# A change to a kernel

A Trainium2 kernel in raw Bass. Each change is traced through the code before it is run; then its result is given, and at the end why.

## The inputs

From the reference program:

~~~python
D_MODEL = 1024
BATCH = 1
SEQ = 256
DEPTH = 1
PLE_DIM = 256
MIX_WIDTH = D_MODEL
HG_WIDTH = D_MODEL // 2
HG_HEADS = 4
HG_DK = HG_WIDTH // HG_HEADS
HG_DV = HG_WIDTH // HG_HEADS
HG_CHUNK = 64
SB_WIDTH = MIX_WIDTH - HG_WIDTH
SB_HEADS = 8
SB_DH = SB_WIDTH // SB_HEADS
SB_BLOCK = 128
D_FF = -(-8 * D_MODEL // (3 * 256)) * 256
IN_COLS = 4 * HG_WIDTH + 3 * SB_WIDTH
EPS = 1e-6
D_MIX = D_MODEL
D_LRU = D_MIX // 2
LRU_HEADS = 8
LRU_HEAD_DIM = D_LRU // LRU_HEADS
CONV_WIDTH = 4
LRU_C = 8.0
D_GLA = D_MIX - D_LRU
GLA_HEADS = 4
GLA_DV = D_GLA // GLA_HEADS
GLA_DK = GLA_DV // 2
GLA_GATE_RANK = 16
GLA_GATE_NORM = 16.0
GLA_CHUNK = 64
N_GROUPS = 4
EXPERTS_PER_GROUP = 8
N_EXPERTS = N_GROUPS * EXPERTS_PER_GROUP
TOP_K = 2
D_EXPERT = D_MODEL // 2
MOE_BLOCK = 256
D_IN_PROJ = 2 * D_LRU + 2 * GLA_HEADS * GLA_DK + 2 * D_GLA + GLA_GATE_RANK
_drawn_inputs = setup_inputs
def setup_inputs(seed=0):
    out = dict(first_inputs(seed))
    for name, value in second_inputs(seed + 1).items():
        if name != "x":
            out[name + "_2"] = value
    return out
def setup_inputs(seed=0):
    import zlib
    import numpy as np
    out = dict(_drawn_inputs(seed))
    spreads = {}
    factors = {'conv_b_2': 3.393,
     'lru_br_2': 23.312,
     'lru_bi_2': 7.56,
     'gla_ba_2': 8.0,
     'b_coarse_2': 28.581,
     'b_fine_2': 8.0}
    for name, (base, spread) in spreads.items():
        noise = np.random.default_rng([zlib.crc32(name.encode()), seed]).standard_normal(out[name].shape)
        drawn = base * np.exp(spread * noise) if base else spread * noise
        out[name] = __import__('jax').numpy.asarray(drawn.astype(out[name].dtype))
    for name, factor in factors.items():
        out[name] = (out[name] * factor).astype(out[name].dtype)
    return out
~~~

## The kernel

This version passes the check below. Parts that the changes do not touch are left out, as marked.

~~~python
from contextlib import ExitStack
import concourse.bass as bass
from concourse import mybir
F32 = mybir.dt.float32
F32R = mybir.dt.float32r
I32 = mybir.dt.int32
U32 = mybir.dt.uint32
ALU = mybir.AluOpType
ACT = mybir.ActivationFunctionType
AX = mybir.AxisListType
P = 128
EPS = 1e-6
SQRT_2_OVER_PI = 0.7978845608028654
GELU_CUBIC = 0.044715
NEG_BIG = -1.0e30
def build_program(nc, d, out):
    T, D = d["x"].shape[1:]
    KT = D // P
    TT = T // P
# ... lines 20 to 23 left out
    HW = d["hg_out_norm"].shape[1]
    HT = HW // P
    HG_HEADS = HT
    SB_DH = 64
    SB_HEADS = HW // SB_DH
    SCALE_SB = float(SB_DH) ** -0.5
    GLA_HEADS, GLA_DK = 4, 64
    GLA_QT = GLA_HEADS * GLA_DK // P
    GLA_CHUNK = 64
# ... lines 33 to 43 left out
    CH = 2048
    assert (T, D, DE, NE) == (256, 1024, 512, 32) and HW == 512
    ctx = ExitStack()
    with ctx:
        def sb(name, shape, dt=F32):
            return ctx.enter_context(nc.sbuf_tensor(name, shape, dt))
        shared, outs = {}, 0
        for n, (norm, tiles) in enumerate((("n1", KT), ("nhg", HT), ("nsb", HT), ("npost", KT),
                                           ("nffn", KT), ("nfpost", KT), ("nmix2", KT),
                                           ("nffn2", KT))):
            for part in ("ss", "rms", "rinv"):
                shared[f"{norm}_{part}"] = (f"norm_{part}", n)
# ... lines 56 to 69 left out
        for n, layer in enumerate(("proj1", "wout1", "ffn", "pgate", "proj2", "wout2")):
            for part in ("hi", "lo"):
                shared[f"{layer}_src_{part}"] = (f"src_{part}", 4 * n)
# ... lines 73 to 76 left out
            for name in names:
                shared.setdefault(name, (name, 1))
# ... lines 79 to 86 stand in the diff
                           ("lru_root", 1), ("gout_ready", 1), ("og_out", 2), ("og_sq", 2),
# ... lines 88 to 94 stand in the diff
                           ("b64_ready", 8), ("b256_ready", 2), ("la_ready", 4), ("gi_ready", 1),
                           ("gelu_a", 2), ("gelu_in", 1), ("a2_ready", 1), ("lru_m", 1),
                           ("gelu_y", 1), ("u_ready", 1), ("lru_h", 4), ("og_rinv", 2),
# ... lines 98 to 104 stand in the diff
                          ("ohg_done", 2), ("osb_done", 2), ("y_done", 1), ("pp_done", 4))),
                ("pe_b", (("glr_done", 1), ("gv_done", 2), ("ga_done", 1), ("lgate_done", 2),
# ... lines 107 to 114 left out
        def sem(name):
            name, _ = shared.get(name, (name, 0))
            if name not in sems:
                sems[name] = ctx.enter_context(nc.semaphore(name))
            return sems[name]
        def with_float32r(name, shape):
            at = -(-nc.sbuf_base // 32) * 32
            plain = sb(name, shape)
            return plain, nc.alloc_sbuf_tensor_at(name + "_r", shape, F32R, offset=at)
        Wlo, Wlo_r = with_float32r("Wlo", [P, 6 * CH])
        Whi, Whi_r = with_float32r("Whi", [P, 6 * CH])
        slot = [Wlo[:, i * CH:(i + 1) * CH] for i in range(6)]
        slot += [Whi[:, i * CH:(i + 1) * CH] for i in range(6)]
        slot_r = [Wlo_r[:, i * CH:(i + 1) * CH] for i in range(6)]
        slot_r += [Whi_r[:, i * CH:(i + 1) * CH] for i in range(6)]
        projR = sb("projR", [P, (IN1 // P) * T])
        R24, R24_r = with_float32r("R24", [P, 3 * KT * T])
        hT = sb("hT", [P, KT * T])
        mixin = sb("mixin", [P, KT * T])
        G4 = sb("G4", [P, HT * T])
        T4, T4_r = with_float32r("T4", [P, HT * T])
        V4 = sb("V4", [P, TT * HW])
        SV4 = sb("SV4", [P, TT * HW])
        S4 = sb("S4", [P, HT * T])
        SX2 = sb("SX2", [P, HT * P])
        rms = sb("rms", [P, HT * T])
        uT = R24[:, 0:KT * T]
        sq = R24[:, KT * T:2 * KT * T]
        xk = R24[:, 2 * KT * T:3 * KT * T]
# ... lines 144 to 158 stand in the diff
        brow = sb("brow", [P, P])
        vec = sb("vec", [P, P])
        badaT = sb("badaT", [P, 6 * KT])
        modT = sb("modT", [P, 6 * KT])
        small = sb("small", [P, 64])
# ... lines 164 to 175 left out
        bank = [ctx.enter_context(nc.psum_tensor(f"bank{i}", [P, 512], F32)) for i in range(8)]
        def tile(region, k, n=1):
            return region[:, k * T:(k + n) * T]
        def half(region, k, t):
            return region[:, k * T + t * P:k * T + (t + 1) * P]
# ... lines 181 to 191 left out
        def upto(name, value=1):
            _, before = shared.get(name, (name, 0))
            return sem(name), value + before
# ... lines 195 to 256 left out
        def act_source(act, name, src, at, ready):
            for b in range(4):
                ready(b)
                act.activation(tile(R24_r[:, at[0]:at[0] + KT * T], 2 * b, 2), tile(src, 2 * b, 2),
                               ACT.Copy).then_inc(sem(f"{name}_src_hi"), 1)
        def dve_source(dve, name, src, at):
            for b in range(4):
                dve.wait_ge(*upto(f"{name}_src_hi", b + 1))
                dve.tensor_tensor(tile(R24_r[:, at[1]:at[1] + KT * T], 2 * b, 2),
                                  tile(src, 2 * b, 2),
                                  tile(R24_r[:, at[0]:at[0] + KT * T], 2 * b, 2).bitcast(F32),
                                  ALU.subtract).then_inc(sem(f"{name}_src_lo"), 1)
# ... lines 269 to 289 left out
        def act_norm(act, name, src, n, width, ready, layer=None):
# ... lines 291 to 298 left out
            act.activation(rms_of(name), bank[7][:, 0:T], ACT.Sqrt, bias=epsc[:, :],
                           scale=1.0 / width).then_inc(sem(f"{name}_rms"), 1)
# ... lines 301 to 333 left out
        gfin = rms
        gs = sb("gs", [P, 2 * KT])
        lru = sb("lru", [P, 4 * HT])
# ... lines 337 to 341 left out
        tbl = sb("tbl", [1, 2 * NE], I32)
# ... lines 343 to 345 left out
        xsT = projR[:, 0:KT * PADDED].rearrange("p (k s) -> p k s", k=KT)
# ... lines 347 to 351 left out
        PwT = G4[:, :].rearrange("p (c t) -> p c t", t=T)
        xw = [S4[:, 0:KT * WIN], S4[:, KT * WIN:2 * KT * WIN]]
        sil, hid = V4[2 * WIN:P, 0:256], V4[2 * WIN:P, 256:512]
        hidw = V4[:, 256:512]
        hidT, yb = SV4[:, 0:P], SV4[:, P:P + 256]
# ... lines 357 to 368 stand in the diff
            return mixin[:, b * 512:(b + 1) * 512]
        block = ctx.enter_context(nc.Block())
# ... lines 371 to 374 left out
        ADA_B = 6 * D // CH
# ... lines 376 to 379 left out
        def _(sp):
# ... lines 381 to 393 left out
            with sp.Fori(0, (KT - 2) // 2) as i:
                for par in range(2):
                    r = i * 2 + (1 + par)
                    for j in range(2):
                        sp.wait_ge(*upto(f"proj1_lo{j}", r * 2))
                        sp_load(sp, proj1, r, j)
                        for b in ADA_AFTER[j]:
                            sp.wait_ge(*upto(f"ada_done{b}", r))
                            ada_load(r + 1, par, b)
            for b in range(2):
                sp.wait_ge(*upto(f"ada_done{b}", KT))
# ... lines 405 to 431 left out
            for b in range(ADA_B):
                sp.wait_ge(*upto(f"ada_done{b}", KT))
# ... lines 434 to 489 left out
            sp.wait_ge(*upto("stored", 16 * TT))
        @block.gpsimd
# ... lines 492 to 518 stand in the diff
                pool.memset(second, 1.0).then_inc(sem("c1"), 1)
                pool.wait_ge(*upto("c1", n + 1))
                pool.affine_select(out=second, in_=second, compare_op=ALU.is_ge, fill=0.0, base=0,
                                   pattern=[[-2 * L, P // (2 * L)], [0, L]], channel_multiplier=1
                                   ).then_inc(sem("c1"), 1)
                pool.wait_ge(*upto("c1", n + 2))
                pool.affine_select(out=second, in_=second, compare_op=ALU.is_ge, fill=0.0, base=L - 1,
                                   pattern=[[2 * L, P // (2 * L)], [0, L]], channel_multiplier=-1
                                   ).then_inc(sem("c1"), 1)
                n += 3
            ch = lmask[:, CHUNK, :].rearrange("p (n l) -> p n l", l=GLA_CHUNK)
            pool.memset(ch, 1.0).then_inc(sem("c1"), 1)
            pool.wait_ge(*upto("c1", n + 1))
            pool.affine_select(out=ch, in_=ch, compare_op=ALU.is_ge, fill=0.0, base=0,
                               pattern=[[GLA_CHUNK, P // GLA_CHUNK], [1, GLA_CHUNK]],
                               channel_multiplier=-1).then_inc(sem("c1"), 1)
            pool.wait_ge(*upto("c1", n + 2))
            pool.affine_select(out=ch, in_=ch, compare_op=ALU.is_ge, fill=0.0, base=0,
                               pattern=[[-GLA_CHUNK, P // GLA_CHUNK], [0, GLA_CHUNK]],
                               channel_multiplier=1).then_inc(sem("c1"), 1)
            pool.affine_select(out=lmask[:, DIAG, :], in_=lmask[:, DIAG, :],
                               compare_op=ALU.not_equal, fill=1.0, base=0, pattern=[[-1, P]],
                               channel_multiplier=1).then_inc(sem("c1"), 1)
            pool.wait_ge(*upto("crep_ready", KT))
            with pool.Fori(0, KT - 1) as i:
                pool.wait_ge(*upto("ada_done2", i + 1))
                pool.tensor_copy(cnow, crep[:, bass.ds(i * 32 + 32, 32)]
# ... lines 546 to 553 stand in the diff
            pool.memset(wrb[:, :], 0.0).then_inc(sem("bd_zero"), 1)
            pool.memset(wib[:, :], 0.0).then_inc(sem("bd_zero"), 1)
            pool.wait_ge(*upto("vT_done"))
            pool.iota(iot[:, :], pattern=[[1, SLOTS]], base=0, channel_multiplier=0,
                      allow_small_or_imprecise_dtypes=True).then_inc(sem("iotas"), 1)
            pool.iota(iotg[:, :], pattern=[[0, TT], [1, NE]], base=0, channel_multiplier=0,
# ... lines 560 to 585 stand in the diff
                    pool.wait_ge(*upto(part, tiles * (b + 1)))
                    pool.tensor_tensor(tile(hT, 2 * b, 2), tile(hT, 2 * b, 2), tile(mixT, 2 * b, 2),
                                       ALU.add).then_inc(sem(name), 1)
# ... lines 589 to 627 left out
        def _(act):
# ... lines 629 to 642 left out
            act.wait_ge(*upto("c0", 7))
            act_norm(act, "n1", hT, KT, D, lambda b: act.wait_ge(*upto("hT_ready", b + 1)))
            act.wait_ge(*upto("vT_done"))
            act.activation(vec[:, 0:NV], bank[4][:, 0:NV], ACT.Copy).then_inc(sem("vec_ready"), 1)
            act.activation(badaT[:, :], bank[4][:, P:P + 6 * KT], ACT.Copy
                           ).then_inc(sem("vec_ready"), 1)
            act.activation(pT[:, :], bank[5][:, :], ACT.Copy).then_inc(sem("pT_ready"), 1)
            act.wait_ge(*upto("lbd_ready"))
            act.activation(small[:, 4:8], small[:, 0:4], ACT.Sigmoid).then_inc(sem("lb_ready"), 1)
            act.activation(small[:, 8:12], small[:, 0:4], ACT.Sigmoid, scale=-1.0
                           ).then_inc(sem("lb_ready"), 1)
            act.wait_ge(*upto("vec_ready", 2))
            act.activation(small[:, 16:24], vec[:, VO["c_2"]:VO["c_2"] + KT], ACT.Sigmoid
                           ).then_inc(sem("csig_ready"), 1)
            act_first(act, proj1)
            act_source(act, "proj1", uT, SRC_HI, lambda b: act.wait_ge(*upto("n1_out", 2 * b + 2)))
            act_dense(act, proj1, projR)
            act.wait_ge(*upto("proj1_out0", IN1 // 512))
            act.wait_ge(*upto("proj1_out1", IN1 // 512))
            act.activation(T4[:, :], tile(projR, 4, 4), ACT.Sigmoid).then_inc(sem("hg_sig"), 1)
            act.activation(S4[:, :], tile(projR, 0, 4), ACT.Sigmoid).then_inc(sem("hg_sig"), 1)
            act.wait_ge(*upto("f_ready", 4))
# ... lines 665 to 696 stand in the diff
                act.wait_ge(*upto("sx_ready", h + 1))
                act.activation(zb[:, h * 384:(h + 1) * 384], zb[:, h * 384:(h + 1) * 384], ACT.Exp
                               ).then_inc(sem("a_ready"), 1)
            for b in range(2):
                act.wait_ge(*upto("ohg_done", b + 1))
                act.activation(tile(mixin, 2 * b, 2), bank[b][:, :], ACT.Copy
                               ).then_inc(sem("ohg_out"), 1)
            act_norm(act, "nhg", mixin, HT, HW, lambda b: act.wait_ge(*upto("ohg_out", b + 1)))
            for b in range(2):
                act.wait_ge(*upto("osb_done", b + 1))
                act.activation(tile(mixin, HT + 2 * b, 2), bank[2 + b][:, :], ACT.Copy
# ... lines 708 to 722 left out
            act.activation(slot_r[6], slot[0], ACT.Copy).then_inc(sem("gate_hi"), 1)
            act.wait_ge(*upto("up_full", 16))
            act.activation(slot_r[8], slot[1], ACT.Copy).then_inc(sem("up_hi"), 1)
            act_norm(act, "nffn", hT, KT, D, lambda b: act.wait_ge(*upto("h1_ready", b + 1)))
            act.wait_ge(*upto("wout1_out1", 2))
            act_source(act, "ffn", uT, SRC_HI, lambda b: act.wait_ge(*upto("nffn_out", 2 * b + 2)))
            def ffn_parts(i, last):
# ... lines 730 to 732 left out
                if not last:
                    act.wait_ge(*upto("gate_full", i * 16 + 32))
                    act.activation(slot_r[6], slot[0], ACT.Copy).then_inc(sem("gate_hi"), 1)
                act.wait_ge(*upto("down_full", i * 16 + 16))
                act.wait_ge(*upto("down_done", i))
                act.activation(slot_r[10], slot[4], ACT.Copy).then_inc(sem("down_hi"), 1)
                act.wait_ge(*upto("hid_ready", i + 1))
                act.activation(T4_r[:, 0:512], S4[:, 512:1024], ACT.Copy).then_inc(sem("hid_hi"), 1)
                if not last:
                    act.wait_ge(*upto("up_full", i * 16 + 32))
                    act.wait_ge(*upto("up_done", i + 1))
                    act.activation(slot_r[8], slot[1], ACT.Copy).then_inc(sem("up_hi"), 1)
# ... lines 745 to 760 left out
            act.activation(lru[:, 0:HT], lam, ACT.Abs).then_inc(sem("lam"), 1)
            act.wait_ge(*upto("lam", 1))
            act.activation(lru[:, 0:HT], lru[:, 0:HT], ACT.Exp, scale=-1.0).then_inc(sem("lam"), 1)
            act.wait_ge(*upto("lam", 2))
            act.activation(lru[:, 0:HT], lru[:, 0:HT], ACT.Ln, bias=1.0).then_inc(sem("lam"), 1)
            act_dense(act, pgate, mixT, ACT.Sigmoid)
            def shift(name, mod_tile):
                for k in range(KT):
                    act.wait_ge(*upto(f"{name}_out", k + 1))
                    act.activation(tile(uT, k), tile(uT, k), ACT.Identity,
                                   bias=modT[:, mod_tile + k:mod_tile + k + 1]
# ... lines 772 to 779 left out
            act.activation(glr[:, :], bank[4][0:GATE_RANK, 0:T], ACT.Copy).then_inc(sem("glr_out"), 1)
# ... lines 781 to 787 left out
            for k in range(GLA_QT):
                act.activation(lsx[:, k * T:(k + 1) * T], bank[4][:, k * T:(k + 1) * T], ACT.Identity,
                               bias=v("gla_ba_2", k)).then_inc(sem("ga"), 1)
            act.wait_ge(*upto("ga", 2))
            act.activation(lsx[:, 512:1024], lsx[:, 0:512], ACT.Abs).then_inc(sem("ga"), 1)
# ... lines 793 to 800 left out
            act.activation(e2[0], b64, ACT.Exp, scale=IG).then_inc(sem("ge_ready"), 1)
            act.activation(e2[1], b64, ACT.Exp, scale=-IG).then_inc(sem("ge_ready"), 1)
            for n in range(2):
                act.wait_ge(*upto("gd_ready", 2 * n + 2))
                act.activation(e2[n], e2[n], ACT.Exp, scale=IG).then_inc(sem("ge_ready"), 1)
            for n, (b0, dst, bias) in enumerate(((0, T4, "lru_br_2"), (2, G4, "lru_bi_2"))):
                act.wait_ge(*upto("lgate_done", n + 1))
                for k in range(HT):
                    act.activation(tile(dst, k), bank[b0 + k // 2][:, (k % 2) * T:(k % 2 + 1) * T],
                                   ACT.Sigmoid, bias=v(bias, k)).then_inc(sem("lgate_out"), 1)
            act.wait_ge(*upto("la_ready", HT))
            act.activation(A8, T4[:, :], ACT.Exp).then_inc(sem("lru_a"), 1)
            act.activation(th, T4[:, :], ACT.Tanh, scale=-1.0).then_inc(sem("lru_th"), 1)
            act.wait_ge(*upto("gelu_in"))
            act.activation(gel, gel, ACT.Tanh, scale=SQRT_2_OVER_PI).then_inc(sem("gelu_tanh"), 1)
# ... lines 816 to 819 left out
            for b in range(2):
# ... lines 821 to 823 left out
                act.activation(tile(XC, 2 * b, 2), bank[b][:, :], ACT.Copy).then_inc(sem("og_out"), 1)
# ... lines 825 to 829 left out
            for b in range(2):
                act.wait_ge(*upto("og_ss", b + 1))
                act.activation(rms[:, b * 512:(b + 1) * 512], bank[2 + b][:, :], ACT.Sqrt,
                               bias=epsc[:, :], scale=1.0 / P).then_inc(sem("og_rms"), 1)
# ... lines 834 to 839 left out
            act.activation(lgT, bank[0][0:NL, 0:T], ACT.Copy).then_inc(sem("lgt_out"), 1)
            act.wait_ge(*upto("cs_ready"))
            act.activation(rt[:, 0:TT * NG], rt[:, 0:TT * NG], ACT.Exp).then_inc(sem("ec_ready"), 1)
# ... lines 843 to 847 left out
            act.activation(rs[:, 8:8 + TT], rs[:, 8:8 + TT], ACT.Exp).then_inc(sem("e21_ready"), 1)
# ... lines 849 to 861 left out
            def window(par, name, count):
# ... lines 863 to 870 left out
                act.activation(yb, bank[4 + par][:, 0:256], ACT.Copy).then_inc(sem(f"{name}y_out{par}"), 1)
# ... lines 872 to 900 left out
            for t in range(TT):
# ... lines 902 to 905 left out
                act.activation(rs[:, 22 + t:23 + t], rs[:, 20 + t:21 + t], ACT.Sqrt, bias=epsc[:, :],
                               scale=1.0 / D).then_inc(sem("fin_rms"), 1)
        @block.tensor
        def _(pe):
# ... lines 910 to 929 left out
            def ada(n, par, b, c, first, last):
# ... lines 931 to 935 left out
                mm.then_inc(sem(f"ada_done{b}"), 1)
# ... lines 937 to 958 left out
            for n, first in enumerate((8, 24)):
                for t in range(TT):
                    if n:
                        pe.wait_ge(*upto("vtok_ready", t + 1))
                    for c in range(4):
                        mm = pe.transpose(bank[2 + t][:, c * P:(c + 1) * P],
                                          half(projR, first + c, t), ident[:, :])
                    mm.then_inc(sem("vtok_done"), 1)
            pe.wait_ge(*upto("vtok_ready", 2 * TT))
            for h in range(SB_HEADS):
                if h >= 4:
                    pe.wait_ge(*upto("z_out", h - 3))
                r = slice((h % 2) * 64, (h % 2) * 64 + 64)
                q, k = tile(projR, 16 + h // 2)[r, :], tile(projR, 20 + h // 2)[r, :]
                pe.matmul(bank[h % 4][:, 0:256], k[:, 0:P], q[:, 0:T], start=True, stop=True)
# ... lines 974 to 983 stand in the diff
                        if L == P and t:
# ... lines 985 to 1020 stand in the diff
            for h in range(HG_HEADS):
                o = bank[h // 2][:, (h % 2) * T:(h % 2 + 1) * T]
                v0, v1 = (V4[:, t * HW + h * P:t * HW + (h + 1) * P] for t in range(TT))
                pe.matmul(o[:, 0:P], v0, half(S4, h, 0), start=True, stop=True)
                pe.matmul(o[:, P:T], v0, SX2[:, h * P:(h + 1) * P], start=True, stop=False)
                mm = pe.matmul(o[:, P:T], v1, half(S4, h, 1), start=False, stop=True)
                if h % 2:
                    mm.then_inc(sem("ohg_done"), 1)
            for h in range(SB_HEADS):
                pe.wait_ge(*upto("a_ready", h + 1))
                a = zb[:, h * 384:(h + 1) * 384]
# ... lines 1032 to 1121 left out
            for n, L in enumerate((0, 64, P)):
# ... lines 1123 to 1125 left out
                for h in range(GLA_HEADS):
                    r = slice((h % 2) * 64, (h % 2) * 64 + 64)
                    for t in range(TT):
                        if L == P and t:
                            continue
                        kt, qt = (0, 1) if L == P else (t, t)
# ... lines 1132 to 1308 left out
        def _(dve):
# ... lines 1310 to 1312 left out
            dve.tensor_tensor(small[:, 0:4], vec[:, g:g + HT], vec[:, g + HT:g + 2 * HT],
                              ALU.subtract).then_inc(sem("lbd_ready"), 1)
            dve_norm(dve, "n1", hT, lambda k: v("attn_pre_norm", k), uT, KT)
            dve.wait_ge(*upto("csig_ready"))
# ... lines 1317 to 1320 left out
            for k in range(KT):
                dve.tensor_scalar(crep[:, k * 32:(k + 1) * 32], ones[:, 0:32], csil[:, k:k + 1], None,
                                  ALU.mult).then_inc(sem("crep_ready"), 1)
            dve_first(dve, proj1)
            dve_source(dve, "proj1", uT, SRC_HI)
            dve_dense(dve, proj1)
            dve.wait_ge(*upto("lb_ready", 2))
            dve.wait_ge(*upto("hg_sig", 1))
            for h in range(HT):
                dve.tensor_scalar(tile(T4, h), tile(T4, h), small[:, 8 + h:9 + h],
                                  small[:, 4 + h:5 + h], ALU.mult, ALU.add
                                  ).then_inc(sem("f_ready"), 1)
            dve.wait_ge(*upto("hg_sig", 2))
            dve.wait_ge(*upto("proj1_out0", IN1 // 512))
            dve.tensor_tensor(tile(projR, 0, 4), tile(projR, 0, 4), S4[:, :], ALU.mult
                              ).then_inc(sem("q_ready"), 1)
            dve.wait_ge(*upto("hg_sig", 4))
            for h in range(HT):
                dve.tensor_scalar(tile(projR, 4 + h), tile(projR, 4 + h), small[:, 8 + h:9 + h], None,
# ... lines 1340 to 1402 stand in the diff
                    modT[:, b * 16:(b + 1) * 16].rearrange("p (j c) -> p j c", c=4),
                    bank[4 + b][:, :].rearrange("p (c j r) -> p j c r", c=4, r=32)[:, :, :, 0],
                    badaT[:, b * 16:(b + 1) * 16].rearrange("p (j c) -> p j c", c=4), ALU.add
                ).then_inc(sem("mod_ready"), 1)
# ... lines 1407 to 1414 stand in the diff
            dve.wait_ge(*upto("nhg_out", HT))
            dve.tensor_tensor(mixin[:, 0:HT * T], mixin[:, 0:HT * T], tile(projR, 12, 4), ALU.mult
# ... lines 1417 to 1424 left out
            def lo(raw, hi, dst, name, count):
                dve.wait_ge(*upto(f"{name}_hi", count))
                dve.tensor_tensor(dst, raw, hi.bitcast(F32), ALU.subtract
# ... lines 1428 to 1430 left out
            dve_norm(dve, "nffn", hT, lambda k: v("ffn_pre_norm", k), uT, KT)
            dve_source(dve, "ffn", uT, SRC_HI)
# ... lines 1433 to 1456 left out
            dve.wait_ge(*upto("mod_ready", ADA_B))
            for n, (name, sc) in enumerate((("g_mix_2", KT), ("g_ffn_2", 4 * KT))):
                dve.scalar_tensor_tensor(out=gs[:, n * KT:(n + 1) * KT], in0=modT[:, sc:sc + KT],
                                         scalar=1.0, in1=vec[:, VO[name]:VO[name] + KT],
                                         op0=ALU.add, op1=ALU.mult).then_inc(sem("gs_ready"), 1)
# ... lines 1462 to 1477 left out
            for k in range(HT):
                dve.tensor_scalar(tile(XC, k), tile(projR, k), v("conv_w_2", 3 * HT + k),
                                  v("conv_b_2", k), ALU.mult, ALU.add).then_inc(sem("conv"), 1)
            for sh in range(1, 4):
                for k in range(HT):
                    dve.wait_ge(*upto("conv", HT * (sh - 1) + k + 1))
                    dve.scalar_tensor_tensor(
                        out=tile(XC, k)[:, sh:T], in0=tile(projR, k)[:, 0:T - sh],
                        scalar=v("conv_w_2", (3 - sh) * HT + k), in1=tile(XC, k)[:, sh:T],
                        op0=ALU.mult, op1=ALU.add).then_inc(sem("conv"), 1)
            dve.wait_ge(*upto("ga", 5))
            ls = lsx[:, 0:512]
            dve.scalar_tensor_tensor(out=ls, in0=ls, scalar=0.0, in1=lsx[:, 512:1024], op0=ALU.min,
                                     op1=ALU.subtract).then_inc(sem("ls_ready"), 1)
# ... lines 1492 to 1513 left out
            for n, L in enumerate((64, P)):
                bv, ev = blocks(b256, L), blocks(e2[n], L)
                ref = bv[:, :, L - 1:L].to_broadcast([P, 512 // (2 * L), L])
# ... lines 1517 to 1530 left out
            for n, L in enumerate((64, P)):
                dve.wait_ge(*upto("ge_ready", 3 + n))
                ev, o = blocks(e2[n], L), (n + 1) % 2
                if n:
                    dve.wait_ge(*upto("gl_done", 2))
                dve.tensor_tensor(blocks(k2[o], L)[:, :, 0:L], blocks(gk, L)[:, :, 0:L],
                                  ev[:, :, 0:L], ALU.mult).then_inc(sem("gqk_ready"), 1)
# ... lines 1538 to 1553 left out
            dve.tensor_tensor(G4[:, :], G4[:, :], XC, ALU.mult).then_inc(sem("gi_ready"), 1)
# ... lines 1555 to 1609 left out
            def step(ins):
# ... lines 1611 to 1778 left out
~~~

## The check

Each version is built for the chip and then run in the instruction-level simulator with its race detector on. The run must end, and the outputs must be finite and agree with the reference within bounds. A version can fail by a data race, a semaphore race, a deadlock, NaN or inf, wrong values, a read of memory that it has not written, or a refusal by the build. The simulator fills memory that was never written with NaN and refuses most reads of bytes that still belong to an earlier tile.

## Change 1, to the kernel above

~~~diff
--- before.py
+++ after.py
@@ -79,8 +79,8 @@
         levels = 8
         for engine, steps in (
                 ("act_a", (("hT_ready", 4), ("vec_ready", 2), ("pT_ready", 1), ("lb_ready", 2),
-                           ("csig_ready", 1), ("hg_sig", 4), ("g_ready", 1), ("vtok_ready", 4),
-                           ("z_out", 8), ("e_ready", levels), ("a_ready", 8),
+                           ("csig_ready", 1), ("hg_sig", 4), ("vtok_ready", 4),
+                           ("half_kept", 2 * (levels - 1)), ("a_ready", 8),
                            ("ohg_out", 2), ("osb_out", 2), ("y_out", 4), ("pp_out", 4))),
                 ("act_b", (("lam", 3), ("glr_out", 1), ("gv_out", 2), ("ga", 5), ("ge_ready", 4),
                            ("lgate_out", 8), ("lru_a", 1), ("lru_th", 1), ("gelu_tanh", 1),
@@ -88,7 +88,7 @@
                            ("og_rms", 2), ("lgt_out", 1), ("ec_ready", 1), ("h2tok", 4),
                            ("e21_ready", 1), ("x2tok", 4), ("xs_out", 8), ("pwt_out", 2), ("yt_out", 8))),
                 ("dve_a", (("lbd_ready", 1), ("csil_ready", 1), ("crep_ready", 8), ("f_ready", 4),
-                           ("q_ready", 1), ("k_ready", 4), ("hgate_ready", 1), ("b_ready", 4),
+                           ("q_ready", 1), ("k_ready", 4), ("hgate_ready", 1), ("z_out", 8),
                            ("mod_ready", 3),
                            ("sx_ready", 8), ("ohg_ready", 1), ("ple_ready", 4))),
                 ("dve_b", (("gs_ready", 2), ("lam_v", 3), ("conv", 16), ("ls_ready", 1),
@@ -98,7 +98,7 @@
                            ("og_normed", 2), ("x2_ready", 8), ("cs_ready", 1), ("a_set", 1),
                            ("dm_ready", 1), ("h2lo", 4), ("tbl_ready", 2), ("psel_ready", 2), ("pw_ready", 2),
                            ("x3_ready", 4))),
-                ("pool_a", (("lv_zero", 5), ("z_pos", 8), ("sp_full", 8), ("lm_ready", 8),
+                ("pool_a", (("lv_zero", 1),
                             ("h1_ready", 4), ("h2_ready", 4), ("h3_ready", 4))),
                 ("pe_a", (("xT_done", 4), ("vT_done", 1), ("vtok_done", 4), ("z_done", 8),
                           ("lv_done", levels + 1), ("mod_done", 3), ("sx_done", 8),
@@ -144,15 +144,14 @@
         mixT = Whi[:, 5 * CH:6 * CH]
         zb = Whi[:, 0:3072]
         lb_ = Whi[:, 3072:6144]
-        eb = Whi[:, 6144:9216]
         ident = sb("ident", [P, P])
         ones = sb("ones", [P, T])
-        tri_ge = sb("tri_ge", [P, P])
+        ntri_ge = sb("ntri_ge", [P, P])
         tri_lt = sb("tri_lt", [P, P])
         LEVELS = [1, 2, 4, 8, 16, 32, 64]
         lmask = sb("lmask", [P, 9, P])
         DIAG, CHUNK = 7, 8
-        negm = sb("negm", [P, 3 * P])
+        nones = sb("nones", [P, P])
         bigm = sb("bigm", [P, 3 * P])
         epsc = sb("epsc", [P, 1])
         vrow = sb("vrow", [P, P])
@@ -357,12 +356,17 @@
         ystok = projR[:, 0:SLOTS // P * D]
         Wx = [Whi, Wlo]
         WG, WU, WD = 0, KT * DE, 2 * KT * DE
-        qd = [sq[:, 0:1024], sq[:, 1024:2048]]
-        kd = [xk[:, 0:1024], xk[:, 1024:2048]]
-        ed = [uT[:, 0:1024], uT[:, 1024:2048]]
+        qd = [sq[:, 0:1024], sq[:, 1024:2048], uT[:, 0:1024]]
+        kd = [xk[:, 0:1024], xk[:, 1024:2048], uT[:, 1024:2048]]
         ALL_LEVELS = LEVELS + [P]
         NC1 = 3 * len(LEVELS) + 4
-        hb = G4[:, :]
+        tot = {1: T4[:, :]}
+        for n, L in enumerate(LEVELS[1:]):
+            tot[L] = rms[:, 1024 - 1024 // 2 ** n:1024 - 1024 // 2 ** (n + 1)]
+        def level_q(li):
+            return qd[li % 3]
+        def level_k(li):
+            return kd[li % 3] if li else tile(projR, 4, 4)
         def blocks(ap, L):
             return ap.rearrange("p (n l) -> p n l", l=2 * L)
         def mod_row(b):
@@ -492,27 +496,26 @@
         def _(pool):
             pool.memset(ones[:, :], 1.0).then_inc(sem("ones_set"), 1)
             pool.memset(ident[:, :], 0.0).then_inc(sem("c0"), 1)
-            pool.memset(tri_ge[:, :], 1.0).then_inc(sem("c0"), 1)
+            pool.memset(ntri_ge[:, :], -1.0).then_inc(sem("c0"), 1)
             pool.memset(tri_lt[:, :], 1.0).then_inc(sem("c0"), 1)
             pool.memset(epsc[:, :], EPS).then_inc(sem("c0"), 1)
-            pool.memset(negm[:, :], -1.0).then_inc(sem("c0"), 1)
+            pool.memset(nones[:, :], -1.0).then_inc(sem("c0"), 1)
             pool.memset(bigm[:, :], 0.0).then_inc(sem("c0"), 1)
             pool.memset(lmask[:, :, :], 0.0).then_inc(sem("c0"), 1)
             pool.wait_ge(*upto("c0", 7))
             pool.affine_select(out=ident[:, :], in_=ident[:, :], compare_op=ALU.not_equal, fill=1.0,
                                base=0, pattern=[[-1, P]], channel_multiplier=1
                                ).then_inc(sem("ident_set"), 1)
-            pool.affine_select(out=tri_ge[:, :], in_=tri_ge[:, :], compare_op=ALU.is_ge, fill=0.0,
+            pool.affine_select(out=ntri_ge[:, :], in_=ntri_ge[:, :], compare_op=ALU.is_ge, fill=0.0,
                                base=0, pattern=[[-1, P]], channel_multiplier=1
                                ).then_inc(sem("const"), 1)
             pool.affine_select(out=tri_lt[:, :], in_=tri_lt[:, :], compare_op=ALU.is_gt, fill=0.0,
                                base=0, pattern=[[1, P]], channel_multiplier=-1
                                ).then_inc(sem("const"), 1)
-            for m, fill in ((negm, 0.0), (bigm, NEG_BIG)):
-                for c in (0, 2):
-                    pool.affine_select(out=m[:, c * P:(c + 1) * P], in_=m[:, c * P:(c + 1) * P],
-                                       compare_op=ALU.is_gt, fill=fill, base=0, pattern=[[1, P]],
-                                       channel_multiplier=-1).then_inc(sem("const"), 1)
+            for c in (0, 2):
+                pool.affine_select(out=bigm[:, c * P:(c + 1) * P], in_=bigm[:, c * P:(c + 1) * P],
+                                   compare_op=ALU.is_gt, fill=NEG_BIG, base=0, pattern=[[1, P]],
+                                   channel_multiplier=-1).then_inc(sem("const"), 1)
             n = 0
             for li, L in enumerate(LEVELS):
                 second = blocks(lmask[:, li, :], L)[:, :, L:2 * L]
@@ -546,8 +549,6 @@
                                  ).then_inc(sem("cnow_ready"), 1)
             pool.wait_ge(*upto("proj1_done0", IN1 // 512))
             pool.wait_ge(*upto("proj1_done1", IN1 // 512))
-            for z in (kd[0], qd[0], kd[1], qd[1]):
-                pool.memset(z, 0.0).then_inc(sem("lv_zero"), 1)
             pool.wait_ge(*upto("q_ready"))
             pool.memset(S4[:, :], 0.0).then_inc(sem("lv_zero"), 1)
             pool.wait_ge(*upto("vtok_done", 2 * TT))
@@ -560,26 +561,6 @@
                       allow_small_or_imprecise_dtypes=True).then_inc(sem("iotas"), 1)
             pool.iota(iotc[:, :], pattern=[[0, TT], [1, NG]], base=0, channel_multiplier=0,
                       allow_small_or_imprecise_dtypes=True).then_inc(sem("iotas"), 1)
-            pool.wait_ge(*upto("const", 6))
-            pool.wait_ge(*upto("z_out", SB_HEADS))
-            for h in range(SB_HEADS):
-                pool.tensor_tensor(eb[:, h * 384:(h + 1) * 384], zb[:, h * 384:(h + 1) * 384],
-                                   bigm[:, :], ALU.add).then_inc(sem("zm_ready"), 1)
-            pool.wait_ge(*upto("sp", 1))
-            for h in range(SB_HEADS):
-                c = slice(h * 384, (h + 1) * 384)
-                pool.tensor_scalar(zb[:, c], zb[:, c], 0.0, None, ALU.max).then_inc(sem("z_pos"), 1)
-            pool.wait_ge(*upto("sp", 3))
-            for h in range(SB_HEADS):
-                c = slice(h * 384, (h + 1) * 384)
-                pool.wait_ge(*upto("z_pos", h + 1))
-                pool.tensor_tensor(lb_[:, c], zb[:, c], lb_[:, c], ALU.add
-                                   ).then_inc(sem("sp_full"), 1)
-            for h in range(SB_HEADS):
-                c = slice(h * 384, (h + 1) * 384)
-                pool.wait_ge(*upto("sp_full", h + 1))
-                pool.tensor_tensor(lb_[:, c], lb_[:, c], negm[:, :], ALU.mult
-                                   ).then_inc(sem("lm_ready"), 1)
             for name, part, tiles in (("h1_ready", "npost_out", 2), ("h2_ready", "nfpost_out", 2),
                                       ("h3_ready", "ple_ready", 1)):
                 for b in range(4):
@@ -665,32 +646,44 @@
             act.activation(tile(projR, 4, 4), tile(projR, 4, 4), ACT.Sigmoid, scale=-1.0
                            ).then_inc(sem("hg_sig"), 1)
             act.activation(G4[:, :], tile(projR, 12, 4), ACT.Sigmoid).then_inc(sem("hg_sig"), 1)
-            act.activation(T4[:, :], T4[:, :], ACT.Ln).then_inc(sem("g_ready"), 1)
             for n, dst in enumerate((V4, SV4)):
                 for t in range(TT):
                     act.wait_ge(*upto("vtok_done", n * TT + t + 1))
                     act.activation(dst[:, t * HW:(t + 1) * HW], bank[2 + t][:, :], ACT.Copy
                                    ).then_inc(sem("vtok_ready"), 1)
-            for h in range(SB_HEADS):
-                act.wait_ge(*upto("z_done", h + 1))
-                act.activation(zb[:, h * 384:(h + 1) * 384], bank[h % 4][:, 0:384], ACT.Copy,
-                               scale=SCALE_SB).then_inc(sem("z_out"), 1)
-            for li in range(len(ALL_LEVELS)):
-                act.wait_ge(*upto("d_ready", 2 * li + 2))
-                act.activation(ed[li % 2], ed[li % 2], ACT.Exp).then_inc(sem("e_ready"), 1)
-                if li == 1:
+            def soft(n):
+                step, part = n // 2, slice(n % 2 * 1536, n % 2 * 1536 + 1536)
+                if step == 0:
                     act.wait_ge(*upto("z_out", SB_HEADS))
-                    act.activation(lb_, zb, ACT.Abs).then_inc(sem("sp"), 1)
-                elif li == 2:
-                    act.wait_ge(*upto("sp", 1))
-                    act.activation(lb_, lb_, ACT.Exp, scale=-1.0).then_inc(sem("sp"), 1)
-                elif li == 3:
-                    act.wait_ge(*upto("sp", 2))
-                    act.activation(lb_, lb_, ACT.Ln, bias=1.0).then_inc(sem("sp"), 1)
-                elif li - 4 in range(ADA_B):
-                    act.wait_ge(*upto(f"ada_done{li - 4}", KT))
-                    act.activation(mod_row(li - 4), bank[li][:, :], ACT.Copy
-                                   ).then_inc(sem("ada_row"), 1)
+                    act.activation(lb_[:, part], zb[:, part], ACT.Abs).then_inc(sem("sp"), 1)
+                else:
+                    act.wait_ge(*upto("sp", n - 1))
+                    if step == 1:
+                        act.activation(lb_[:, part], lb_[:, part], ACT.Exp, scale=-1.0
+                                       ).then_inc(sem("sp"), 1)
+                    else:
+                        act.activation(lb_[:, part], lb_[:, part], ACT.Ln, bias=1.0
+                                       ).then_inc(sem("sp"), 1)
+            for li in range(len(ALL_LEVELS) - 1):
+                L = ALL_LEVELS[li]
+                act.wait_ge(*upto("qk_ready", 2 * li + 1))
+                if li:
+                    act.wait_ge(*upto("half_kept", 2 * li))
+                else:
+                    act.wait_ge(*upto("k_ready", 4))
+                if li >= 2:
+                    act.wait_ge(*upto("lv_done", li))
+                act.activation(blocks(level_q(li + 1), L)[:, :, 0:L],
+                               blocks(level_q(li), L)[:, :, 0:L], ACT.Copy
+                               ).then_inc(sem("half_kept"), 1)
+                act.activation(blocks(level_k(li + 1), L)[:, :, L:2 * L],
+                               blocks(level_k(li), L)[:, :, L:2 * L], ACT.Copy
+                               ).then_inc(sem("half_kept"), 1)
+                if li < 6:
+                    soft(li)
+            for b in range(ADA_B):
+                act.wait_ge(*upto(f"ada_done{b}", KT))
+                act.activation(mod_row(b), bank[4 + b][:, :], ACT.Copy).then_inc(sem("ada_row"), 1)
             act.wait_ge(*upto("ada_done1", KT))
             act_first(act, wout1)
             for h in range(SB_HEADS):
@@ -974,10 +967,18 @@
                 pe.matmul(bank[h % 4][:, 256:384], k[:, P:T], q[:, P:T], start=True, stop=True
                           ).then_inc(sem("z_done"), 1)
             pe.wait_ge(*upto("z_out", SB_HEADS))
+            pe.wait_ge(*upto("k_ready", 4))
+            pe.wait_ge(*upto("q_ready"))
+            for h in range(HG_HEADS):
+                for t in range(TT):
+                    mm = pe.matmul(bank[2 + h // 2][:, (h % 2) * T + t * P:(h % 2) * T + (t + 1) * P],
+                                   half(projR, 4 + h, t), half(projR, h, t), start=True, stop=True)
+            mm.then_inc(sem("lv_done"), 1)
             for li, L in enumerate(ALL_LEVELS):
-                pe.wait_ge(*upto("qk_ready", 2 * li + 2))
-                if li >= 2:
-                    pe.wait_ge(*upto("lv_out", 2 * (li - 1)))
+                pe.wait_ge(*upto("qk_ready", 2 * li + 1))
+                if li:
+                    pe.wait_ge(*upto("half_kept", 2 * li))
+                    pe.wait_ge(*upto("lv_out", 2 * li))
                 for h in range(HG_HEADS):
                     b = bank[2 * (li % 2) + h // 2]
                     for t in range(TT):
@@ -985,36 +986,28 @@
                             continue
                         kt, qt = (0, 1) if L == P else (t, t)
                         mm = pe.matmul(b[:, (h % 2) * T + t * P:(h % 2) * T + (t + 1) * P],
-                                       kd[li % 2][:, h * T + kt * P:h * T + (kt + 1) * P],
-                                       qd[li % 2][:, h * T + qt * P:h * T + (qt + 1) * P],
+                                       level_k(li)[:, h * T + kt * P:h * T + (kt + 1) * P],
+                                       level_q(li)[:, h * T + qt * P:h * T + (qt + 1) * P],
                                        start=True, stop=True)
                 mm.then_inc(sem("lv_done"), 1)
-            pe.wait_ge(*upto("k_ready", 4))
-            pe.wait_ge(*upto("q_ready"))
-            pe.wait_ge(*upto("lv_out", 2 * (len(ALL_LEVELS) - 1)))
-            for h in range(HG_HEADS):
-                for t in range(TT):
-                    mm = pe.matmul(bank[h // 2][:, (h % 2) * T + t * P:(h % 2) * T + (t + 1) * P],
-                                   half(projR, 4 + h, t), half(projR, h, t), start=True, stop=True)
-            mm.then_inc(sem("lv_done"), 1)
             for b in range(ADA_B):
                 pe.wait_ge(*upto("ada_row", b + 1))
                 for c in range(4):
                     mm = pe.transpose(bank[4 + b][:, c * P:(c + 1) * P],
                                       mod_row(b)[:, c * P:(c + 1) * P], ident[:, :])
                 mm.then_inc(sem("mod_done"), 1)
-            pe.wait_ge(*upto("const", 6))
+            pe.wait_ge(*upto("const", 4))
             pe.wait_ge(*upto("mod_ready", ADA_B))
             for h in range(SB_HEADS):
-                pe.wait_ge(*upto("lm_ready", h + 1))
+                pe.wait_ge(*upto("lm_ready", h // 4 + 1))
                 if h >= 2:
                     pe.wait_ge(*upto("sx_ready", h - 1))
                 b = bank[4 + h % 2]
                 lm = lb_[:, h * 384:(h + 1) * 384]
-                pe.matmul(b[:, 0:P], tri_ge[:, :], lm[:, 0:P], start=True, stop=True)
-                pe.matmul(b[:, P:T], ones[:, 0:P], lm[:, T:T + P], start=True, stop=False)
-                pe.matmul(b[:, P:T], tri_ge[:, :], lm[:, P:T], start=False, stop=True)
-                pe.matmul(b[:, T:T + P], tri_ge[:, :], lm[:, T:T + P], start=True, stop=True
+                pe.matmul(b[:, 0:P], ntri_ge[:, :], lm[:, 0:P], start=True, stop=True)
+                pe.matmul(b[:, P:T], nones[:, :], lm[:, T:T + P], start=True, stop=False)
+                pe.matmul(b[:, P:T], ntri_ge[:, :], lm[:, P:T], start=False, stop=True)
+                pe.matmul(b[:, T:T + P], ntri_ge[:, :], lm[:, T:T + P], start=True, stop=True
                           ).then_inc(sem("sx_done"), 1)
             pe.wait_ge(*upto("lv_out", 2 * (len(ALL_LEVELS) + 1)))
             pe.wait_ge(*upto("vtok_ready", 2 * TT))
@@ -1340,63 +1333,68 @@
                                   ALU.mult).then_inc(sem("k_ready"), 1)
             dve.tensor_tensor(tile(projR, 12, 4), tile(projR, 12, 4), G4[:, :], ALU.mult
                               ).then_inc(sem("hgate_ready"), 1)
-            dve.wait_ge(*upto("g_ready"))
-            dve.wait_ge(*upto("hgate_ready"))
-            for h in range(HT):
-                dve.tensor_tensor_scan(tile(G4, h), ones[:, 0:T], tile(T4, h), 0.0, ALU.mult, ALU.add
-                                       ).then_inc(sem("b_ready"), 1)
-            dve.wait_ge(*upto("b_ready", HT))
+            for h in range(SB_HEADS):
+                dve.wait_ge(*upto("z_done", h + 1))
+                if h == 0:
+                    dve.wait_ge(*upto("const", 4))
+                dve.scalar_tensor_tensor(out=zb[:, h * 384:(h + 1) * 384], in0=bank[h % 4][:, 0:384],
+                                         scalar=SCALE_SB, in1=bigm[:, :], op0=ALU.mult, op1=ALU.add
+                                         ).then_inc(sem("z_out"), 1)
+            dve.wait_ge(*upto("f_ready", HT))
             dve.wait_ge(*upto("q_ready"))
             dve.wait_ge(*upto("k_ready", HT))
-            dve.wait_ge(*upto("lv_zero", 5))
+            dve.wait_ge(*upto("lv_zero", 1))
             dve.wait_ge(*upto("c1", NC1))
-            def diffs(li):
+            def grow(li):
                 L = ALL_LEVELS[li]
+                if li:
+                    dve.wait_ge(*upto("qk_ready", 2 * li + 1))
+                    dve.wait_ge(*upto("half_kept", 2 * li))
                 if li >= 2:
-                    dve.wait_ge(*upto("qk_ready", 2 * (li - 1)))
-                bv, ev = blocks(hb, L), blocks(ed[li % 2], L)
-                ref = bv[:, :, L - 1:L].to_broadcast([P, 1024 // (2 * L), L])
-                dve.tensor_tensor(ev[:, :, 0:L], ref, bv[:, :, 0:L], ALU.subtract
-                                  ).then_inc(sem("d_ready"), 1)
-                dve.tensor_tensor(ev[:, :, L:2 * L], bv[:, :, L:2 * L], ref, ALU.subtract
-                                  ).then_inc(sem("d_ready"), 1)
-            def products(li):
-                L = ALL_LEVELS[li]
-                dve.wait_ge(*upto("e_ready", li + 1))
-                if li >= 2:
-                    dve.wait_ge(*upto("lv_done", li - 1))
-                ev = blocks(ed[li % 2], L)
-                dve.tensor_tensor(blocks(kd[li % 2], L)[:, :, 0:L],
-                                  blocks(tile(projR, 4, 4), L)[:, :, 0:L], ev[:, :, 0:L], ALU.mult
+                    dve.wait_ge(*upto("lv_done", li))
+                if li:
+                    dve.wait_ge(*upto("tot_ready", li))
+                pair = tot[L].rearrange("p (n two) -> p n two", two=2)
+                def other(i):
+                    return pair[:, :, i:i + 1].to_broadcast([P, 1024 // (2 * L), L])
+                dve.tensor_tensor(blocks(level_q(li + 1), L)[:, :, L:2 * L],
+                                  blocks(level_q(li), L)[:, :, L:2 * L], other(0), ALU.mult
                                   ).then_inc(sem("qk_ready"), 1)
-                dve.tensor_tensor(blocks(qd[li % 2], L)[:, :, L:2 * L],
-                                  blocks(tile(projR, 0, 4), L)[:, :, L:2 * L], ev[:, :, L:2 * L],
-                                  ALU.mult).then_inc(sem("qk_ready"), 1)
-            def collect(li, mask):
-                dve.wait_ge(*upto("lv_done", li + 1))
-                if li:
-                    dve.wait_ge(*upto("lv_out", 2 * li))
+                dve.tensor_tensor(blocks(level_k(li + 1), L)[:, :, 0:L],
+                                  blocks(level_k(li), L)[:, :, 0:L], other(1), ALU.mult
+                                  ).then_inc(sem("qk_ready"), 1)
+                if L < 64:
+                    dve.tensor_tensor(tot[2 * L], pair[:, :, 0], pair[:, :, 1], ALU.mult
+                                      ).then_inc(sem("tot_ready"), 1)
+            def collect(n, b0, mask):
+                dve.wait_ge(*upto("lv_done", n + 1))
+                if n:
+                    dve.wait_ge(*upto("lv_out", 2 * n))
                 m = lmask[:, mask, :].bitcast(U32).unsqueeze(1).to_broadcast([P, 4, P])
                 for b in range(2):
                     dve.copy_predicated(
                         S4[:, b * 512:(b + 1) * 512].rearrange("p (n t) -> p n t", t=P), m,
-                        bank[(2 * (li % 2) if li < len(ALL_LEVELS) else 0) + b][:, :].rearrange(
-                            "p (n t) -> p n t", t=P)).then_inc(sem("lv_out"), 1)
-            diffs(0)
-            for li in range(len(ALL_LEVELS)):
-                if li + 1 < len(ALL_LEVELS):
-                    diffs(li + 1)
-                products(li)
-                if li:
-                    collect(li - 1, li - 1)
-            li = len(ALL_LEVELS) - 1
-            dve.wait_ge(*upto("lv_done", li + 1))
+                        bank[b0 + b][:, :].rearrange("p (n t) -> p n t", t=P)
+                    ).then_inc(sem("lv_out"), 1)
+            dve.tensor_tensor(level_q(0), tile(projR, 0, 4), T4[:, :], ALU.mult
+                              ).then_inc(sem("qk_ready"), 1)
+            collect(0, 2, DIAG)
+            for li in range(len(LEVELS)):
+                grow(li)
+                collect(li + 1, 2 * (li % 2), li)
+                if li == 6:
+                    dve.wait_ge(*upto("sp", 6))
+                    for n in range(2):
+                        c = slice(n * 1536, (n + 1) * 1536)
+                        dve.scalar_tensor_tensor(out=lb_[:, c], in0=zb[:, c], scalar=0.0, in1=lb_[:, c],
+                                                 op0=ALU.max, op1=ALU.add).then_inc(sem("lm_ready"), 1)
+            li = len(LEVELS)
+            dve.wait_ge(*upto("lv_done", li + 2))
             for b in range(2):
                 dve.tensor_copy(
                     SX2[:, b * 256:(b + 1) * 256].rearrange("p (h t) -> p h t", t=P),
                     bank[2 * (li % 2) + b][:, :].rearrange("p (h t) -> p h t", t=T)[:, :, 0:P]
                 ).then_inc(sem("lv_out"), 1)
-            collect(li + 1, DIAG)
             for b in range(ADA_B):
                 dve.wait_ge(*upto("mod_done", b + 1))
                 dve.tensor_tensor(
@@ -1407,8 +1405,7 @@
             for h in range(SB_HEADS):
                 c = slice(h * 384, (h + 1) * 384)
                 dve.wait_ge(*upto("sx_done", h + 1))
-                dve.wait_ge(*upto("zm_ready", h + 1))
-                dve.tensor_tensor(zb[:, c], bank[4 + h % 2][:, 0:384], eb[:, c], ALU.add
+                dve.tensor_tensor(zb[:, c], bank[4 + h % 2][:, 0:384], zb[:, c], ALU.add
                                   ).then_inc(sem("sx_ready"), 1)
             dve_first(dve, wout1)
             dve_norm(dve, "nhg", mixin, lambda k: v("hg_out_norm", k), mixin, HT)
~~~

### Trace

1. Hunks in order.
   - Counter table: act_a loses `g_ready` and `z_out`, and `half_kept` (14) replaces `e_ready`. dve_a swaps `b_ready` for `z_out` (8). pool_a keeps `lv_zero` (1) only.
   - Buffers: `eb`, `negm` and `hb` go. `tri_ge` becomes `ntri_ge`, `nones` [128,128] is new, `qd`/`kd` become rings of three, and `tot` lies in T4 and `rms`.
   - Pool: -1 fills, `const` falls from 6 to 4, the zeroing of `qd`/`kd` goes, and so does the softplus work.
   - ACT: `Ln` and the z copies go; `soft` and the half copies come.
   - PE: the diagonal product moves first, into banks 2 and 3, and the levels read the rings.
   - DVE: z with mask, `grow`, `collect`, `lm_ready`, and an in-place sum into `zb`.

2. Does the new recurrence compute the same decays? `level_q(0)` is q*f and `level_k(0)` is k. At size L, q in the second half is multiplied by the first half's total, and k in the first half by the second half's total; ACT copies the other halves. A pair (s,t) that meets at L then has the product of f from s+1 to t. The diagonal uses plain q and k. The algebra holds.

3. Do the `tot` slices fit? For L=2, n=0: `rms[0:512]`. For L=4: 512:768. For L=64, n=5: 992:1008, 16 values, which is 1024/64. `pair` has 1024/(2L) entries, matching `blocks`. `tot[2L]` is written only for L<64, six times, and `grow(6)` waits for `tot_ready` 6. Shapes and counts agree.

4. Shared counters need each name's increments in the list's order. On DVE: f 4, q 1, k 4, hgate 1, z 8, then mod 3, sx 8, as listed. On ACT: hg_sig 4, vtok 4, half_kept 7*2=14, then a_ready; `sp` and `ada_row` are not in the printed lists. On PE: lv_done is 1+8=9=`levels + 1`. `lm_ready` left pool_a and falls back to its own name. Consistent.

5. Constants: c0 gets ident, ntri_ge, tri_lt, epsc, nones, bigm, lmask, which is 7. `const` gets 2+2=4, and both printed waits ask 4. Other uses of the old names or of `const` in left-out lines cannot be judged.

6. Softplus: z gets -1e30 where masked. Abs gives 1e30, exp of its negative 0, ln(1+0) is 0, max(z,0) is 0, so lm is 0 there. The sign moves into `ntri_ge` and `nones`. `soft(2)` waits `sp` 1 and `soft(5)` waits `sp` 4, which cover the matching half. The DVE read of `zb` after its own write is ordered through `z_out`, ACT's `sp`, and `dve.wait_ge(*upto("sp", 6))`. The in-place `zb` sum follows `sx_done`, which PE gives only after `lm_ready`. Finite and ordered.

7. PSUM: the diagonal fills banks 2 and 3 after `z_out` 8. Level 0 fills 0 and 1. Level 1 refills 2 and 3 after `lv_out` 2, given by `collect(0, 2, DIAG)`. Level 2 refills 0 and 1 after `lv_out` 4. Level 7 uses 2 and 3 after `lv_out` 14, from `collect(6)`. SX2 waits for `lv_done` 9 and reads 2 and 3. Each reuse waits on its reader.

8. Ring reuse: `grow(2)` writes slot 0, last read by level 0, `grow(0)` and ACT trip 0. It waits for `qk_ready` 5, `half_kept` 4 and `lv_done` 2; level 0 is `lv_done` 2. `grow(6)` writes slot 1, last used at level 4, whose `lv_done` is 6, and that is waited. ACT's copies wait for `lv_done` li likewise. Every half of each slot is written, by DVE or ACT, before level li reads it, so dropping the zero fill leaves no unwritten bytes.

9. Do the waits form a cycle? `grow(li)` needs ACT trip li-1; that trip needs `qk_ready` 2li-1 from `grow(li-2)` and `lv_done` li-1. PE level li needs `grow(li-1)` and `collect(li-1)`, both earlier on DVE. No cycle.

10. Is each same-engine read after write on DVE covered? Before the loop DVE waits for its own `f_ready`, `q_ready` and `k_ready`, so T4 and projR are covered. Then `dve.tensor_tensor(level_q(0), tile(projR, 0, 4), T4[:, :], ALU.mult` writes `sq[:, 0:1024]` and raises `qk_ready` to 1. `grow(0)` reads `blocks(level_q(li), L)[:, :, L:2 * L]` from those bytes. Its wait is `if li:` followed by `dve.wait_ge(*upto("qk_ready", 2 * li + 1))`, so at li=0 nothing is waited. ACT and PE take the same wait outside their `if li`.

11. Could another wait cover it indirectly? Between the two stands `collect(0, 2, DIAG)`, which waits for `lv_done` 1. PE's diagonal group waits only for `z_out`, `k_ready` and `q_ready`, all raised before the q*f product, and PE's `qk_ready` 1 wait comes after that `lv_done`. The second `lv_done`, which would imply `qk_ready` 1, is awaited only in `collect(1)`, after `grow(0)`. `half_kept` is also skipped at li=0. No semaphore path orders the write before the read.

12. Does queue order suffice? The Trainium skill's VectorE page says the drain between operations does not make a same-engine read after write safe, and that a semaphore or one intervening DVE operation removed the staleness it measured. Two `copy_predicated` instructions intervene, so silicon may well read right values. That measurement is no semaphore edge for a detector, however. The kernel waits on its own counter even at a distance: the conv loop awaits `conv` with three operations between. The pair in step 10 is unordered in that sense.

13. Weighing: arithmetic, counters, banks and ring reuse hold. The one fault found is the unguarded `sq[:, 0:1024]` read in `grow(0)`, present on every schedule because no wait exists. The forecast is a data race reported on DVE between the q*f product and the first `grow` product. The remaining doubt is whether the detector counts intervening same-engine work as order.

Verdict before the run: it fails with a data race (chance of passing: 18 in 100).

### Result

The version failed with a data race.

~~~text
RaceCondition: Single-core race (core 0)
READ(R24) without proper synchronization with prior op WRITE(R24) which is DVE instruction #70, but this READ is only synchronized with DVE instructions through #69.
Prior Instruction I-4475 : DVE TensorTensor wait:S[c1]>=25 out=[dt.float32@R24_set+2048:[[6144, 128], [1, 1024]]] in=[dt.float32@projR_set:[[7168, 128], [1, 1024]], dt.float32@T4_set:[[1024, 128], [1, 1024]]] op=AluOpType.mult  update:S[qk_ready]++1
Current Instruction I-4479 : DVE TensorTensor out=[dt.float32@R24_set+3073:[[6144, 128], [2, 512]]] in=[dt.float32@R24_set+2049:[[6144, 128], [2, 512]], dt.float32@T4_set:[[1024, 128], [2, 512]]] op=AluOpType.mult  update:S[qk_ready]++1
~~~

## Trying a fix

Step 10 found it. I-4475, DVE #70, writes `R24_set+2048`, the start of `sq`; I-4479 is `grow(0)` reading `R24_set+2049`, step 2, synchronized only through #69. The `qk_ready` wait must stand outside `if li:`; `half_kept` can stay inside.

~~~diff
--- before.py
+++ after.py
@@ -1348,6 +1348,6 @@
             def grow(li):
                 L = ALL_LEVELS[li]
+                dve.wait_ge(*upto("qk_ready", 2 * li + 1))
                 if li:
-                    dve.wait_ge(*upto("qk_ready", 2 * li + 1))
                     dve.wait_ge(*upto("half_kept", 2 * li))
                 if li >= 2:
~~~

At `li` = 0 the wait becomes `qk_ready` 1, which only the q*f product raises, and that product is issued earlier on DVE. So the read is ordered and no deadlock can arise. Later levels keep their counts, and no space is added. The remaining risk is a fault the early stop hid, in the later softplus sums, the bank reuse or a left-out reader; the printed orderings there look complete. Chance of passing: 86 in 100.

The patched version passed the check.

The pass confirms that `qk_ready` 1 orders `grow(0)` behind the product, though the patched version was not run on a chip. The patch cures the fault and gives up no part of the change: later trips ask for the counts they already had. "must stand outside `if li:`" is too strong, since `dve.wait_ge(*upto("qk_ready"))` just before the loop over `grow` would serve too, after `collect(0, 2, DIAG)`.

## Why change 1 failed

The rule comes from the message: a same-engine read needs synchronization with the write. Before the change `products(0)` read `projR`, behind the waits for `q_ready` and `k_ready`, and `ed[0]`, behind `e_ready` 1 from ACT, so each DVE result that fed level 0 had a wait before its read. The VectorE page measured that one intervening DVE op removed the staleness, so a chip is likely unharmed, though the page does not name `copy_predicated` as that op.

The trace in hindsight. The forecast was right, and steps 10 and 11 decided it. Step 11 has one false phrase: the second `lv_done` is "awaited only in `collect(1)`". `grow(2)` and ACT's trip li=2 also wait for `lv_done` 2, but all come after `grow(0)`, so the finding stands. Step 1 is also wrong that pool_a keeps `lv_zero` only: `h1_ready`, `h2_ready` and `h3_ready` (4 each) stay in its list, which does not touch the finding. The result settles the doubt of step 13: two intervening DVE instructions do not count as order for the detector. Step 5 left other uses of the old names and of `const` to omitted lines, and step 4's fallback names also depend on left-out lists; the patched version passed with those lines as they are.

To carry over. When a change adds a first stage that feeds a loop on the same Vector queue, check that trip 0 waits for that stage's semaphore, or for one that is raised only after the stage has completed, or that an explicit drain stands between them, since a wait under `if li:` guards only later trips and other intervening instructions give this race detector no order.
